# A change to a kernel

A Trainium2 kernel in raw Bass. Each change is traced through the code before it is run; then its result is given, and at the end why.

## The inputs

From the reference program:

~~~python
D_MODEL = 1024
BATCH = 1
SEQ = 256
DEPTH = 1
CHUNK = 64
D_CONV = 3 * D_MODEL // 4
CONV_WIDTH = 31
D_SSM = D_MODEL // 4
SSM_GROUP = 16
N_SSM_GROUPS = D_SSM // SSM_GROUP
SSM_STATE = 64
D_IN = 2 * D_CONV + D_SSM + 2 * D_MODEL
N_EXPERTS = 32
TOP_K = 4
D_FF_EXPERT = D_MODEL
SWIGLU_LIMIT = 7.0
SWIGLU_ALPHA = 1.702
MOE_BLOCK = 256
NORM_EPS = 1e-6
kernel_name = "hybrid_conformer_s5_moe_block"
_drawn_inputs = setup_inputs
def setup_inputs(seed: int = 0) -> dict:
    key = jax.random.key(seed)
    ks = jax.random.split(key, 32)
    f32 = jnp.float32
    L, D, G, P, H = DEPTH, D_MODEL, N_SSM_GROUPS, SSM_STATE, SSM_GROUP
    E, F = N_EXPERTS, D_FF_EXPERT
    def nrm(k, shape, scale):
        return jax.random.normal(k, shape, f32) * scale
    log_step = jax.random.uniform(ks[9], (L, G), f32, math.log(1e-3), math.log(1e-1))
    a_re = -0.5 + nrm(ks[7], (L, G, P), 0.01)
    a_im = math.pi * jnp.arange(P, dtype=f32)[None, None, :] + nrm(ks[8], (L, G, P), 0.01)
    return {
        "x": nrm(ks[0], (BATCH, SEQ, D), 1.0),
        "norm_mix_g": 1.0 + nrm(ks[1], (L, D), 0.05),
        "w_in": nrm(ks[2], (L, D, D_IN), D ** -0.5),
        "conv_w": nrm(ks[3], (L, CONV_WIDTH, D_CONV), CONV_WIDTH ** -0.5),
        "conv_b": nrm(ks[4], (L, D_CONV), 0.02),
        "conv_ln_g": 1.0 + nrm(ks[5], (L, D_CONV), 0.05),
        "conv_ln_b": nrm(ks[6], (L, D_CONV), 0.02),
        "w_conv_out": nrm(ks[10], (L, D_CONV, D), D_CONV ** -0.5),
        "ssm_a_re": a_re,
        "ssm_a_im": a_im,
        "ssm_log_step": log_step,
        "ssm_b_re": nrm(ks[11], (L, G, P, H), (2 * H) ** -0.5),
        "ssm_b_im": nrm(ks[12], (L, G, P, H), (2 * H) ** -0.5),
        "ssm_c_re": nrm(ks[13], (L, G, H, P), (2 * P) ** -0.5),
        "ssm_c_im": nrm(ks[14], (L, G, H, P), (2 * P) ** -0.5),
        "ssm_d": nrm(ks[15], (L, D_SSM), 1.0),
        "w_ssm_glu": nrm(ks[16], (L, D_SSM, D_SSM), D_SSM ** -0.5),
        "b_ssm_glu": nrm(ks[17], (L, D_SSM), 0.02),
        "w_ssm_out": nrm(ks[18], (L, D_SSM, D), D_SSM ** -0.5),
        "w_out": nrm(ks[19], (L, D, D), D ** -0.5),
        "norm_ffn_g": 1.0 + nrm(ks[20], (L, D), 0.05),
        "w_router": nrm(ks[21], (L, D, E), D ** -0.5),
        "b_router": nrm(ks[22], (L, E), 0.01),
        "w_gate_up": nrm(ks[23], (L, E, D, 2 * F), D ** -0.5),
        "b_gate_up": nrm(ks[24], (L, E, 2 * F), 0.02),
        "w_down": nrm(ks[25], (L, E, F, D), F ** -0.5),
        "b_down": nrm(ks[26], (L, E, D), 0.02),
        "norm_final_g": 1.0 + nrm(ks[27], (D,), 0.05),
    }
def setup_inputs(seed=0):
    import zlib
    import numpy as np
    out = dict(_drawn_inputs(seed))
    spreads = {}
    factors = {'conv_ln_b': 2.916,
     'ssm_a_re': 64.0,
     'b_ssm_glu': 7.726,
     'b_gate_up': 5.38,
     'b_down': 6.171,
     'ssm_a_im': 2.75,
     'ssm_b_re': 4.07,
     'ssm_b_im': 5.884,
     'ssm_c_re': 3.614,
     'ssm_c_im': 3.244}
    for name, (base, spread) in spreads.items():
        noise = np.random.default_rng([zlib.crc32(name.encode()), seed]).standard_normal(out[name].shape)
        drawn = base * np.exp(spread * noise) if base else spread * noise
        out[name] = __import__('jax').numpy.asarray(drawn.astype(out[name].dtype))
    for name, factor in factors.items():
        out[name] = (out[name] * factor).astype(out[name].dtype)
    return out
~~~

## The kernel

This version passes the check below. Parts that the changes do not touch are left out, as marked.

~~~python
import numpy as np
import concourse.bass as bass
from concourse import mybir
from contextlib import ExitStack
F32 = mybir.dt.float32
BF16 = mybir.dt.bfloat16
I32 = mybir.dt.int32
U32 = mybir.dt.uint32
ALU = mybir.AluOpType
ACT = mybir.ActivationFunctionType
AX = mybir.AxisListType
D = 1024
T = 256
TT = T // 128
KD = D // 128
DC = 768
KC = DC // 128
W = 31
DS = 256
G, P, H = 16, 64, 16
ST = G * P // 128
E = 32
TOPK = 4
FF = 1024
CAP = 64
MORE = T // CAP - 1
EPS = 1e-6
CH = 2048
SLOTS = 24
PER = 12
NCH = 15
WRING = 6
ORDER = [3, 0, 4, 1, 6, 5, 2] + list(range(7, 15))
TWO_PI = 6.283185307179586
C1 = 6.28125
C2 = float(np.float32(np.round((TWO_PI - C1) * 2 ** 20) / 2 ** 20))
C3 = float(TWO_PI - C1 - C2)
ROUND = 12582912.0
SCAN_TAPS = 4
LEVELS = 8
BLOCK_STEPS = 15
AGAIN_STEPS = 6
MORE_STEPS = MORE * BLOCK_STEPS + AGAIN_STEPS
def build(nc, x, norm_mix_g, w_in, conv_w, conv_b, conv_ln_g, conv_ln_b, w_conv_out,
# ... lines 45 to 47 left out
    with ExitStack() as ctx:
        def sb(name, shape, dt=F32):
            return ctx.enter_context(nc.sbuf_tensor(name, shape, dt))
        def sem(name):
            return ctx.enter_context(nc.semaphore(name))
        ring = sb("ring", [128, SLOTS * CH])
        def at(slot, n, off=0):
            return ring[:, slot * CH + off:slot * CH + off + n]
        def grid(ap, *dims):
            names = "abcd"[:len(dims)]
            sizes = {c: d for c, d in zip(names[1:], dims[1:])}
            return ap.rearrange(f"p ({' '.join(names)}) -> p {' '.join(names)}", **sizes)
# ... lines 60 to 75 left out
        PADT = T + W - 1
# ... lines 77 to 84 left out
        NX = len(xs)
        h2T = grid(at(18, CH), TT, KD, 128)
        gffn = at(19, D)
        lg = grid(at(19, 64, 1280), TT, E)
        sel = grid(at(19, 256, 1344), TT * TOPK, E)
        mask = grid(at(19, 64, 1600), TT, E)
        v8 = grid(at(19, 16, 1664), TT, 8)
        idx8 = grid(at(19, 16, 1680), TT, 8).bitcast(U32)
        idxf = grid(at(19, 16, 1696), TT, 8)
        pe4 = grid(at(19, 8, 1712), TT, TOPK)
        gmT = ring[0:E, 19 * CH + 1728:19 * CH + 1728 + T]
        wrt = grid(at(19, KD * E, D), KD, E)
        bdown = ring[0:E, 20 * CH:20 * CH + D]
        tri, ones = at(20, 128, 1024), at(20, 128, 1152)
        rows = sb("rows", [128, TT, D])
# ... lines 100 to 112 left out
        ident = sb("ident", [128, 128])
        iota = sb("iota", [128, T], BF16)
        rank = sb("rank", [128, TT, E + 1])
        gate = sb("gate", [128, TT, E + 1])
        pick = sb("pick", [128, TT, CAP])
        spread = sb("spread", [128, TT, 2, CAP])
        spT = sb("spT", [128, 2, TT, 128])
        biasb = sb("biasb", [96, 4 * 512], BF16)
        esel = sb("esel", [96, E + 1], BF16)
        onehot = sb("onehot", [96, 2, CAP], BF16)
        nums = sb("nums", [1, 2 * E + 1], I32)
        numf = pick[0:1, :, :].rearrange("p t s -> p (t s)")[:, 0:3 * E + 1]
        late = spread[:, :, :, :].rearrange("p t d s -> p (t d s)")
        par = late[:, 0:54]
        taps = grid(late[:, 54:54 + KC * W], KC, W)
# ... lines 128 to 134 left out
        brow = ring[0:1, 19 * CH + 1984:19 * CH + 1984 + E]
# ... lines 136 to 141 left out
        bank = [ctx.enter_context(nc.psum_tensor(f"bank{i}", [128, 512], F32)) for i in range(8)]
# ... lines 143 to 160 left out
        ffn_in = sem("ffn_in")
        down_in = sem("down_in")
# ... lines 163 to 165 left out
        dve_own = sem("dve_own")
        pool_own = sem("pool_own")
        consts = sem("consts")
# ... lines 169 to 188 left out
        win_pe = sem("win_pe")
# ... lines 190 to 215 left out
        x1_pe = sem("x1_pe")
        wout_used = sem("wout_used")
# ... lines 218 to 220 left out
        h_ready = sem("h_ready")
        h2T_pe = sem("h2T_pe")
        h2T_act = sem("h2T_act")
        h2T_dve = sem("h2T_dve")
        logits_pe = sem("logits_pe")
        top8 = sem("top8")
        probs = sem("probs")
        mask_ready = sem("mask_ready")
        cum_pe = sem("cum_pe")
        gates_ready = sem("gates_ready")
        gmT_pe = sem("gmT_pe")
        gmT_sb = sem("gmT_sb")
        bdown_pe = sem("bdown_pe")
        nums_ready = sem("nums_ready")
        biasb_ready = sem("biasb_ready")
        pick_ready = sem("pick_ready")
# ... lines 237 to 253 left out
        step = sem("step")
# ... lines 255 to 264 left out
        def _(sp):
# ... lines 266 to 275 left out
            def load_win(c):
                if c >= WRING:
                    sp.wait_ge(win_pe, c - WRING + 1)
                sp.dma_start(grid(at(c % WRING, CH), KD, 256),
                             win_v[:, :, ORDER[c] * 256:ORDER[c] * 256 + 256]).then_inc(win_in[c % WRING], 16)
# ... lines 281 to 298 left out
            def load(e, j, half):
                if j < KD:
                    src, dst = gu_v[e, j], at(half * PER + j, CH)
                else:
                    src, dst = dn_v[e, j - KD], grid(at(half * PER + j, CH), 2, D)
                sp.dma_start(dst, src).then_inc(slot_in[half * PER + j], 16)
# ... lines 305 to 337 left out
            with sp.Fori(0, E // 2 - 1) as i:
                for half in range(2):
                    e = i * 2 + half
                    with sp.If(any_more > 0):
                        over = sp.value_load(nums[0:1, bass.ds(e, 1)], min_val=0, max_val=1)
                        with sp.If(over > 0):
                            before = sp.value_load(nums[0:1, bass.ds(e + E, 1)], min_val=0, max_val=E)
                            sp.wait_ge(step, before * MORE_STEPS + MORE_STEPS)
                            sp.sem_inc(passed, 1)
                    for j in range(PER):
                        sp.wait_ge(chunk_used, e * PER + j + 1)
                        load(e + 2, j, half)
            sp.wait_ge(chunk_used, E * PER - PER)
            sp.dma_start(at(0, D), norm_final_g.unsqueeze(0).to_broadcast([128, D])).then_inc(fin_in, 16)
            for t in range(TT):
                sp.wait_ge(o_ready, t + 1)
# ... lines 354 to 356 left out
        def _(pool):
            own = [0]
            def link(ins):
                own[0] += 1
                ins.then_inc(pool_own, 1)
                pool.wait_ge(pool_own, own[0])
# ... lines 363 to 408 left out
            for k in range(LEVELS):
                L = 1 << k
# ... lines 411 to 453 left out
        def _(act):
# ... lines 455 to 474 left out
            def take(n):
                c = ORDER[n]
                src = bank[4 + n % 4][:, :]
                act.wait_ge(win_pe, n + 1)
                if c in (3, 4, 5):
                    if c > 3:
                        act.wait_ge(win_dve, c - 3)
                    s.activation(sig_a, grid(src, 2, T), ACT.Sigmoid).then_inc(win_act, 1)
                elif c == 6:
                    s.activation(uT, grid(src, 2, T), ACT.Copy).then_inc(win_act, 1)
                elif c < 11:
                    s.activation(gateC[:, 2 * (c - 7):2 * (c - 7) + 2, :], grid(src, 2, T), ACT.Sigmoid).then_inc(win_act, 1)
                else:
                    s.activation(gateS[:, 2 * (c - 11):2 * (c - 11) + 2, :], grid(src, 2, T), ACT.Sigmoid).then_inc(win_act, 1)
            def bu_copy(t):
                act.wait_ge(bu_pe, t + 1)
                if t >= 2:
                    act.wait_ge(turned, t - 1)
                s.activation(bu[t % 2], grid(bank[t % 2][:, :], 2, T), ACT.Copy).then_inc(bu_sb, 1)
# ... lines 494 to 503 left out
            bu_copy(2)
            take(7)
            bu_copy(3)
            take(8)
            bu_copy(4)
            bu_copy(5)
            take(9)
            bu_copy(6)
            take(10)
            bu_copy(7)
            act.wait_ge(tables, 1)
            for n in (11, 12, 13):
                take(n)
            act.wait_ge(y_pre, 1)
            s.activation(ygelu, yglu, ACT.Gelu_apprx_tanh).then_inc(y_gelu, 1)
# ... lines 519 to 529 left out
                s.activation(silu[:, k, :], conv[:, k, :], ACT.Silu, scale=p_lg[:, k:k + 1], bias=p_lb[:, k:k + 1])\
                    .then_inc(silu_ready, 1)
            for t in range(TT):
                act.wait_ge(*((x1_pe, 1), (wout_used, 4))[t])
                for h in range(2):
                    last = s.activation(area[:, 512 * h + 1024 * t:512 * h + 1024 * t + 512], bank[2 * t + h][:, :], ACT.Square,
                                        accum_out=ss4[:, 2 * t + h:2 * t + h + 1])
                last.then_inc(x1_sq, 1)
                act.wait_ge(var_h, t + 1)
                s.activation(rstd[:, t:t + 1], ss[:, t:t + 1], ACT.Sqrt).then_inc(std_h, 1)
            for t in range(TT):
                act.wait_ge(h2T_pe, 2 * t + 1)
                s.activation(h2T[:, t, 0:4, :], grid(bank[4 + 2 * t][:, :], 4, 128), ACT.Copy).then_inc(h2T_act, 1)
            for t in range(TT):
                act.wait_ge(top8, t + 1)
                s.activation(pe4[:, t, :], v8[:, t, 0:TOPK], ACT.Exp, bias=neg_top[:, t:t + 1],
                             accum_out=top_sum[:, t:t + 1]).then_inc(probs, 1)
            act.wait_ge(gmT_pe, 1)
            s.activation(gmT, bank[7][0:E, 0:T], ACT.Copy).then_inc(gmT_sb, 1)
            def h_row_copy():
                return s.activation(hrow, bank[6][:, :], ACT.Copy)
            def h_T_copy():
                return s.activation(heT, grid(bank[7][:, :], 4, 128), ACT.Copy)
            def a_T_copy():
                return s.activation(actT, grid(bank[7][:, :], 4, 128), ACT.Copy)
            def y_row_copy():
                return s.activation(yrow, bank[6][:, :], ACT.Copy)
            def sigmoid():
                return s.activation(sg, gc, ACT.Sigmoid, scale=1.702)
            def spread_copy():
                s.activation(spT[0:64, 0, :, :], grid(bank[6][0:64, 0:T], 2, 128), ACT.Copy)
                return s.activation(spT[64:128, 1, :, :], grid(bank[6][64:128, 0:T], 2, 128), ACT.Copy)
# ... lines 562 to 567 left out
            with act.Fori(0, E // 2) as i:
                for half in range(2):
# ... lines 570 to 582 left out
                    with act.If(any_more > 0):
                        over = act.value_load(nums[0:1, bass.ds(e, 1)], min_val=0, max_val=1)
                        with act.If(over > 0):
                            before = act.value_load(nums[0:1, bass.ds(e + E, 1)], min_val=0, max_val=E)
                            with act.Fori(0, MORE) as b:
                                o = before * MORE_STEPS + b * BLOCK_STEPS
                                act.wait_ge(step, o + 3)
                                h_row_copy().then_inc(step, 1)
                                act.wait_ge(step, o + 5)
# ... lines 592 to 596 left out
                                a_T_copy().then_inc(step, 1)
                                act.wait_ge(step, o + 14)
                                y_row_copy().then_inc(step, 1)
                            a = before * MORE_STEPS + MORE * BLOCK_STEPS
                            act.wait_ge(step, a + 3)
                            h_row_copy().then_inc(step, 1)
                            act.wait_ge(step, a + 5)
# ... lines 604 to 615 left out
        def _(dve):
            v = nc.vector
            own = [0]
            def link(ins):
                own[0] += 1
                ins.then_inc(dve_own, 1)
                dve.wait_ge(dve_own, own[0])
            def var_of_sum(n):
                return v.tensor_scalar(ss, ss, 1.0 / n, EPS, ALU.mult, ALU.add)
# ... lines 625 to 674 left out
            def gated(j):
                n = ORDER.index(j)
                dve.wait_ge(win_pe, n + 1)
                dve.wait_ge(win_act, (1, 2, 4)[j])
                v.tensor_tensor(vT[:, 2 * j:2 * j + 2, W - 1:PADT], sig_a, grid(bank[4 + n % 4][:, :], 2, T),
                                ALU.mult).then_inc(win_dve, 1)
                dve.wait_ge(win_dve, j + 1)
# ... lines 682 to 762 left out
            def row_var(t):
                link(v.tensor_tensor(ss[:, t:t + 1], ss4[:, 2 * t:2 * t + 1], ss4[:, 2 * t + 1:2 * t + 2], ALU.add))
                return v.tensor_scalar(ss[:, t:t + 1], ss[:, t:t + 1], 1.0 / D, EPS, ALU.mult, ALU.add)
            def normed(t, dst, g):
                link(v.reciprocal(rstd[:, t:t + 1], rstd[:, t:t + 1]))
                for h in range(2):
                    c = slice(h * 512, h * 512 + 512)
                    last = v.scalar_tensor_tensor(dst[:, c], bank[2 * t + h][:, :], rstd[:, t:t + 1], g[:, c], ALU.mult, ALU.mult)
                return last
            dve.wait_ge(ffn_in, 48)
            for t in range(TT):
                dve.wait_ge(x1_sq, t + 1)
                row_var(t).then_inc(var_h, 1)
                dve.wait_ge(std_h, t + 1)
                normed(t, rows[:, t, :], gffn).then_inc(h_ready, 1)
            for t in range(TT):
                dve.wait_ge(h2T_pe, 2 * t + 2)
                v.tensor_copy(h2T[:, t, 4:8, :], grid(bank[5 + 2 * t][:, :], 4, 128)).then_inc(h2T_dve, 1)
            for t in range(TT):
                dve.wait_ge(logits_pe, t + 1)
                link(v.tensor_copy(lg[:, t, :], bank[4 + 2 * t][:, 0:E]))
                link(v.max(out=v8[:, t, :], in_=lg[:, t, :]))
            for t in range(TT):
                v.tensor_scalar(neg_top[:, t:t + 1], v8[:, t, 0:1], -1.0, None, ALU.mult).then_inc(top8, 1)
            for t in range(TT):
                last = v.max_index(out=idx8[:, t, :], in_max=v8[:, t, :], in_values=lg[:, t, :])
            link(last)
            link(v.tensor_copy(idxf, idx8))
            selv = sel.rearrange("p (t k) e -> p t k e", t=TT)
            dve.wait_ge(consts, 4)
            for t in range(TT):
                last = v.tensor_tensor(selv[:, t], iota[:, 0:E].unsqueeze(1).to_broadcast([128, TOPK, E]),
                                       idxf[:, t, 0:TOPK].unsqueeze(2).to_broadcast([128, TOPK, E]), ALU.is_equal)
            link(last)
            for t in range(TT):
                last = v.tensor_reduce(mask[:, t, :], selv[:, t].rearrange("p k e -> p e k"), AX.X, ALU.add)
            last.then_inc(mask_ready, 1)
            dve.wait_ge(probs, TT)
            link(v.reciprocal(top_sum, top_sum))
            for t in range(TT):
                last = v.tensor_scalar(pe4[:, t, :], pe4[:, t, :], top_sum[:, t:t + 1], None, ALU.mult)
            link(last)
            dve.wait_ge(mask_ready, 1)
            for t in range(TT):
                last = v.tensor_tensor(selv[:, t], selv[:, t], pe4[:, t, :].unsqueeze(2).to_broadcast([128, TOPK, E]), ALU.mult)
            link(last)
            for t in range(TT):
                last = v.tensor_reduce(gate[:, t, 0:E], selv[:, t].rearrange("p k e -> p e k"), AX.X, ALU.add)
            last.then_inc(gates_ready, 1)
            dve.wait_ge(cum_pe, 1)
            link(v.scalar_tensor_tensor(rank[:, :, 0:E], grid(bank[5][:, 0:TT * E], TT, E), 1.0, mask, ALU.add, ALU.mult))
            link(v.tensor_scalar(rank[:, :, 0:E], rank[:, :, 0:E], -1.0, None, ALU.add))
            over_f, upto, before_f = numf[:, 0:E], numf[:, E + 1:2 * E + 1], numf[:, 2 * E + 1:3 * E + 1]
            link(v.tensor_scalar(over_f, bank[6][0:1, 0:E], float(CAP), None, ALU.is_gt))
            link(v.tensor_tensor_scan(upto, over_f, over_f, 0.0, ALU.add, ALU.bypass))
            link(v.tensor_tensor(before_f, upto, over_f, ALU.subtract))
            v.tensor_copy(nums[:, 0:E], over_f)
            v.tensor_copy(nums[:, E:2 * E], before_f)
            v.tensor_copy(nums[:, 2 * E:2 * E + 1], upto[:, E - 1:E]).then_inc(nums_ready, 1)
            def picks(e, slot, buf):
                for t in range(TT):
                    v.tensor_scalar(pick[:, t, :], slot, rank[:, t, bass.ds(e, 1)], None, ALU.is_equal)
                return v.tensor_copy(onehot[:, buf, :], esel[:, bass.ds(e, 1)].to_broadcast([96, CAP]))
            def spreads(e, slot):
                both = slot.unsqueeze(1).to_broadcast([128, 2, CAP])
                for t in range(TT):
                    last = v.tensor_scalar(spread[:, t, :, :], both, rank[:, t, bass.ds(e, 1)], gate[:, t, bass.ds(e, 1)],
                                           ALU.is_equal, ALU.mult)
                return last
            def clip_gate():
                return v.tensor_scalar(gc, bank[4][:, :], 7.0, None, ALU.min)
            def clip_lin():
                return v.tensor_scalar(lc, bank[5][:, :], 7.0, -7.0, ALU.min, ALU.max)
            def lin_times_gate():
                return v.scalar_tensor_tensor(lc, lc, 1.0, gc, ALU.add, ALU.mult)
            def times_sigmoid():
                return v.tensor_tensor(lc, lc, sg, ALU.mult)
            first = iota[:, 0:CAP]
            dve.wait_ge(consts, 9)
            dve.wait_ge(gmT_sb, 1)
            dve.wait_ge(nums_ready, 1)
            v.memset(yrow, 0.0).then_inc(y_row, 1)
            picks(0, first, 0).then_inc(pick_ready, 1)
            any_more = dve.value_load(nums[0:1, 2 * E:2 * E + 1], min_val=0, max_val=E)
            with dve.Fori(0, E // 2) as i:
                for half in range(2):
                    e = i * 2 + half
                    dve.wait_ge(h_pe, e + 1)
                    picks(e + 1, first, 1 - half).then_inc(pick_ready, 1)
                    dve.wait_ge(chunk_used, e * PER + KD)
                    clip_gate().then_inc(g_clip, 1)
                    clip_lin().then_inc(lin_ready, 1)
# ... lines 855 to 860 left out
                    with dve.If(any_more > 0):
                        over = dve.value_load(nums[0:1, bass.ds(e, 1)], min_val=0, max_val=1)
                        with dve.If(over > 0):
                            before = dve.value_load(nums[0:1, bass.ds(e + E, 1)], min_val=0, max_val=E)
                            with dve.Fori(0, MORE) as b:
                                o = before * MORE_STEPS + b * BLOCK_STEPS
                                slot = iota[:, bass.ds(b * CAP + CAP, CAP)]
                                dve.wait_ge(step, o + 1)
                                picks(e, slot, half)
# ... lines 870 to 874 left out
                                lin_times_gate().then_inc(step, 1)
                                dve.wait_ge(step, o + 10)
                                times_sigmoid().then_inc(step, 1)
                            a = before * MORE_STEPS + MORE * BLOCK_STEPS
                            dve.wait_ge(step, a + 1)
                            v.memset(yrow, 0.0)
                            picks(e + 1, first, 1 - half).then_inc(step, 1)
                            dve.wait_ge(step, a + 6)
                            dve.sem_inc(passed, 1)
# ... lines 884 to 890 left out
        def _(pe):
# ... lines 892 to 906 left out
            ACT_TAKES = {n: i + 1 for i, n in enumerate([0, 2, 4, 5] + list(range(7, NCH)))}
            DVE_TAKES = {1: 1, 3: 2, 6: 3}
            def freed(n):
                if n in DVE_TAKES:
                    pe.wait_ge(win_dve, DVE_TAKES[n])
                else:
                    pe.wait_ge(win_act, ACT_TAKES[n])
            def project(n):
                if n >= 4:
                    freed(n - 4)
                pe.wait_ge(win_in[n % WRING], 16 * (n // WRING + 1))
                w = grid(at(n % WRING, CH), KD, 256)
                for m in range(2):
                    for k in range(KD):
                        if n == 0 and m == 0:
                            pe.wait_ge(hT_ready, k + 1)
                        last = mm(bank[4 + n % 4][:, m * T:m * T + T], w[:, k, m * 128:m * 128 + 128], hT[:, k, :],
                                  start=(k == 0), stop=(k == KD - 1))
                last.then_inc(win_pe, 1)
            def raw_transpose(raw, b):
                for ct in range(2):
                    for ri in range(2):
                        last = tr(bank[b][:, (2 * ct + ri) * 128:(2 * ct + ri) * 128 + 128], raw[:, ct, ri, :], ident[:, :])
                last.then_inc(rawT_pe, 1)
            def bu_mm(t):
                if t >= 2:
                    pe.wait_ge(bu_sb, t - 1)
                r = slice(t % 4 * 32, t % 4 * 32 + 32)
                for ri in range(2):
                    last = mm(bank[t % 2][:, ri * T:ri * T + T], bT[r, t // 4, ri, :], uT[r, t // 4, :], start=True, stop=True)
                last.then_inc(bu_pe, 1)
            def y_mm(t):
                pe.wait_ge(states, t + 1)
                r = slice(t % 4 * 32, t % 4 * 32 + 32)
                for ri in range(2):
                    last = mm(bank[3][r, t // 4 * T:t // 4 * T + T], cT[:, t // 4, ri, r], xs[t % NX][:, ri, :],
                              start=(ri == 0), stop=(ri == 1))
                last.then_inc(y_pe, 1)
# ... lines 945 to 963 left out
                bu_mm(t)
            project(6)
            project(7)
            for n, bs, ts in ((8, (4, 5), ()), (9, (6, 7), ()), (10, (), ()), (11, (), (0, 1, 2, 3)), (12, (), (4, 5)),
                              (13, (), (6, 7))):
                for t in bs:
                    bu_mm(t)
                project(n)
                for t in ts:
                    y_mm(t)
            pe.wait_ge(consts, 8)
            pe.wait_ge(conv_done, KC)
            pe.wait_ge(bu_sb, ST)
            for k in range(KC):
                last = mm(bank[0][:, 0:T], ones, conv[:, k, :], start=(k == 0), stop=(k == KC - 1))
            last.then_inc(mean_pe, 1)
            project(14)
            pe.wait_ge(y_gelu, 1)
            pe.wait_ge(glu_in, 16)
            for m in range(2):
# ... lines 984 to 1017 left out
                    pe.wait_ge(ssm_gated, 4)
                    for n in range(4):
                        mm(bank[n][:, :], ident[:, :], x_sb[:, n // 2, n % 2 * 512:n % 2 * 512 + 512], start=True, stop=False)
            pe.wait_ge(wout_in, 16)
            for t in range(TT):
                for k in range(KD):
                    pe.wait_ge(mixed, k // 2 + 1)
                    for h in range(2):
                        last = mm(bank[2 * t + h][:, :], gateC[:, k, t * 128:t * 128 + 128], wout[:, k, h * 512:h * 512 + 512],
                                  start=False, stop=(k == KD - 1))
                    if t == 1 and k % 2:
                        last.then_inc(wout_used, 1)
                if t == 0:
                    last.then_inc(x1_pe, 1)
            pe.wait_ge(ffn_in, 48)
            for t in range(TT):
                pe.wait_ge(h_ready, t + 1)
                for k in range(KD):
                    last = tr(bank[4 + 2 * t + k // 4][:, k % 4 * 128:k % 4 * 128 + 128],
                              rows[:, t, k * 128:k * 128 + 128], ident[:, :])
                    if k % 4 == 3:
                        last.then_inc(h2T_pe, 1)
            for t in range(TT):
                pe.wait_ge(h2T_act, t + 1)
                pe.wait_ge(h2T_dve, t + 1)
                for k in range(KD):
                    mm(bank[4 + 2 * t][:, 0:E], h2T[:, t, k, :], wrt[:, k, :], start=(k == 0), stop=False)
                mm(bank[4 + 2 * t][:, 0:E], ones[0:1, :], brow[:, :], start=False, stop=True).then_inc(logits_pe, 1)
            pe.wait_ge(consts, 9)
            pe.wait_ge(mask_ready, 1)
            pe.wait_ge(top8, TT)
            mm(bank[5][:, 0:E], tri, mask[:, 0, :], start=True, stop=True)
            mm(bank[5][:, E:2 * E], ones, mask[:, 0, :], start=True, stop=False)
            mm(bank[5][:, E:2 * E], tri, mask[:, 1, :], start=False, stop=True)
            mm(bank[6][0:1, 0:E], ones[:, 0:1], mask[:, 0, :], start=True, stop=False)
            mm(bank[6][0:1, 0:E], ones[:, 0:1], mask[:, 1, :], start=False, stop=True).then_inc(cum_pe, 1)
            pe.wait_ge(gates_ready, 1)
            for t in range(TT):
                last = tr(bank[7][0:E, t * 128:t * 128 + 128], gate[:, t, 0:E], ident[:, :])
            last.then_inc(gmT_pe, 1)
            pe.wait_ge(gmT_sb, 1)
            pe.wait_ge(down_in, 16)
            for n in range(4):
                last = mm(bank[n][:, :], gmT[:, n // 2 * 128:n // 2 * 128 + 128], bdown[:, n % 2 * 512:n % 2 * 512 + 512],
                          start=False, stop=False, skip_group_check=True)
            last.then_inc(bdown_pe, 1)
            def gather():
                for t in range(TT):
                    for h in range(2):
                        last = mm(bank[6][64 * h:64 * h + 64, :], pick[:, t, :], rows[:, t, h * 512:h * 512 + 512],
                                  start=(t == 0), stop=(t == TT - 1))
                return last
            def transposes(src):
                for m in range(4):
                    last = tr(bank[7][:, m * 128:m * 128 + 128], src[:, m * 128:m * 128 + 128], ident[:, :])
                return last
            def spread_transposes():
                for t in range(TT):
                    last = tr(bank[6][:, t * 128:t * 128 + 128], spread[:, t, :, :].rearrange("p a b -> p (a b)"), ident[:, :])
                return last
# ... lines 1078 to 1093 left out
            def down(half, uses=None):
                for k in range(KD):
                    if uses is not None and k % 2 == 0:
                        pe.wait_ge(slot_in[half * PER + KD + k // 2], uses)
                    w = grid(at(half * PER + KD + k // 2, CH), 2, D)
                    for h in range(2):
                        last = mm(bank[6][64 * h:64 * h + 64, :], actT[:, k % 4, k // 4 * 64:k // 4 * 64 + 64],
                                  w[:, k % 2, h * 512:h * 512 + 512], start=(k == 0), stop=(k == KD - 1))
                    if uses is not None and k % 2:
                        last.then_inc(chunk_used, 1)
                return last
            def scatter():
                for n in range(4):
                    last = mm(bank[n][:, :], spT[:, n % 2, n // 2, :], yrow, start=False, stop=False, skip_group_check=True)
                return last
            pe.wait_ge(pick_ready, 1)
            gather().then_inc(h_pe, 1)
            pe.wait_ge(h_row, 1)
            transposes(hrow).then_inc(hT_pe, 1)
            pe.wait_ge(nums_ready, 1)
            any_more = pe.value_load(nums[0:1, 2 * E:2 * E + 1], min_val=0, max_val=E)
            with pe.Fori(0, E // 2) as i:
                for half in range(2):
                    e = i * 2 + half
                    pe.wait_ge(h_T, e + 1)
                    gate_up(half, half, i * 16 + 16)
                    pe.wait_ge(pick_ready, e + 2)
                    pe.wait_ge(y_row, e + 1)
                    gather().then_inc(h_pe, 1)
# ... lines 1123 to 1133 left out
                    with pe.If(any_more > 0):
                        over = pe.value_load(nums[0:1, bass.ds(e, 1)], min_val=0, max_val=1)
                        with pe.If(over > 0):
                            before = pe.value_load(nums[0:1, bass.ds(e + E, 1)], min_val=0, max_val=E)
                            pe.wait_ge(y_row, e + 2)
                            pe.sem_inc(passed, 1)
                            with pe.Fori(0, MORE) as b:
                                o = before * MORE_STEPS + b * BLOCK_STEPS
                                pe.wait_ge(step, o)
                                scatter().then_inc(step, 1)
                                pe.wait_ge(step, o + 2)
# ... lines 1145 to 1151 left out
                                transposes(lc).then_inc(step, 1)
                                pe.wait_ge(step, o + 13)
                                down(half).then_inc(step, 1)
                            a = before * MORE_STEPS + MORE * BLOCK_STEPS
                            pe.wait_ge(step, a)
                            scatter().then_inc(step, 1)
                            pe.wait_ge(step, a + 2)
# ... lines 1159 to 1168 left out
_INS = ["x", "norm_mix_g", "w_in", "conv_w", "conv_b", "conv_ln_g", "conv_ln_b", "w_conv_out",
# ... lines 1170 to 1172 left out
def kernel(**inputs):
    import concourse.bacc as bacc
    from concourse.bass_utils import run_bass_kernel_spmd
    nc = bacc.Bacc("TRN2", target_bir_lowering=False, num_devices=1, dynamic_dma_scratch_size=64)
    arrays = {n: np.ascontiguousarray(inputs[n]) for n in _INS}
    args = [nc.dram_tensor(n, arrays[n].shape, F32, kind="ExternalInput").ap() for n in _INS]
    out = nc.dram_tensor("out", (1, T, D), F32, kind="ExternalOutput").ap()
    build(nc, *args, out)
    r = run_bass_kernel_spmd(nc, [arrays], core_ids=[0])
    return r.results[0]["out"]
~~~

## The check

Each version is built for the chip and then run in the instruction-level simulator with its race detector on. The run must end, and the outputs must be finite and agree with the reference within bounds. A version can fail by a data race, a semaphore race, a deadlock, NaN or inf, wrong values, a read of memory that it has not written, or a refusal by the build. The simulator fills memory that was never written with NaN and refuses most reads of bytes that still belong to an earlier tile. The race detector takes semaphore waits and drains, with what follows from them, as order. Queue order serves between TensorE's matmuls and transposes, except in the row-tile case below; on another engine it does not order a compute instruction's write after an earlier compute instruction's read, whatever the distance. It also counts as data races, when nothing orders them, two engines on one PSUM bank and 32-partition quadrant, reads included; two matmuls from different row tiles of one tiling mode into one bank and quadrant; and two Pool instructions in which different Q7 cores both read or both write the same 16 partitions, the cores being counted from each operand's start partition. A wait on an engine's compute instruction covers its earlier compute instructions. Most reads of SBUF or PSUM bytes last written under another tensor's name are refused, padding included.

## Change 1, to the kernel above

~~~diff
--- before.py
+++ after.py
@@ -37,6 +37,7 @@
 C3 = float(TWO_PI - C1 - C2)
 ROUND = 12582912.0
 SCAN_TAPS = 4
+WARM = 10, 6
 LEVELS = 8
 BLOCK_STEPS = 15
 AGAIN_STEPS = 6
@@ -121,7 +122,7 @@
         esel = sb("esel", [96, E + 1], BF16)
         onehot = sb("onehot", [96, 2, CAP], BF16)
         nums = sb("nums", [1, 2 * E + 1], I32)
-        numf = pick[0:1, :, :].rearrange("p t s -> p (t s)")[:, 0:3 * E + 1]
+        numf = spread[0:1, :, :, :].rearrange("p t d s -> p (t d s)")[:, 0:3 * E + 1]
         late = spread[:, :, :, :].rearrange("p t d s -> p (t d s)")
         par = late[:, 0:54]
         taps = grid(late[:, 54:54 + KC * W], KC, W)
@@ -342,7 +343,7 @@
                         over = sp.value_load(nums[0:1, bass.ds(e, 1)], min_val=0, max_val=1)
                         with sp.If(over > 0):
                             before = sp.value_load(nums[0:1, bass.ds(e + E, 1)], min_val=0, max_val=E)
-                            sp.wait_ge(step, before * MORE_STEPS + MORE_STEPS)
+                            sp.wait_ge(step, before * MORE_STEPS + MORE_STEPS + 1)
                             sp.sem_inc(passed, 1)
                     for j in range(PER):
                         sp.wait_ge(chunk_used, e * PER + j + 1)
@@ -504,15 +505,11 @@
             bu_copy(2)
             take(7)
             bu_copy(3)
-            take(8)
-            bu_copy(4)
-            bu_copy(5)
-            take(9)
-            bu_copy(6)
-            take(10)
-            bu_copy(7)
             act.wait_ge(tables, 1)
-            for n in (11, 12, 13):
+            for n in (8, 9, 10, 11):
+                take(n)
+                bu_copy(n - 4)
+            for n in (12, 13):
                 take(n)
             act.wait_ge(y_pre, 1)
             s.activation(ygelu, yglu, ACT.Gelu_apprx_tanh).then_inc(y_gelu, 1)
@@ -530,14 +527,16 @@
                 s.activation(silu[:, k, :], conv[:, k, :], ACT.Silu, scale=p_lg[:, k:k + 1], bias=p_lb[:, k:k + 1])\
                     .then_inc(silu_ready, 1)
             for t in range(TT):
-                act.wait_ge(*((x1_pe, 1), (wout_used, 4))[t])
+                if t == 0:
+                    act.wait_ge(x1_pe, 1)
+                else:
+                    act.wait_ge(wout_used, 4)
                 for h in range(2):
                     last = s.activation(area[:, 512 * h + 1024 * t:512 * h + 1024 * t + 512], bank[2 * t + h][:, :], ACT.Square,
                                         accum_out=ss4[:, 2 * t + h:2 * t + h + 1])
                 last.then_inc(x1_sq, 1)
                 act.wait_ge(var_h, t + 1)
                 s.activation(rstd[:, t:t + 1], ss[:, t:t + 1], ACT.Sqrt).then_inc(std_h, 1)
-            for t in range(TT):
                 act.wait_ge(h2T_pe, 2 * t + 1)
                 s.activation(h2T[:, t, 0:4, :], grid(bank[4 + 2 * t][:, :], 4, 128), ACT.Copy).then_inc(h2T_act, 1)
             for t in range(TT):
@@ -585,7 +584,7 @@
                         with act.If(over > 0):
                             before = act.value_load(nums[0:1, bass.ds(e + E, 1)], min_val=0, max_val=E)
                             with act.Fori(0, MORE) as b:
-                                o = before * MORE_STEPS + b * BLOCK_STEPS
+                                o = before * MORE_STEPS + b * BLOCK_STEPS + 1
                                 act.wait_ge(step, o + 3)
                                 h_row_copy().then_inc(step, 1)
                                 act.wait_ge(step, o + 5)
@@ -597,7 +596,7 @@
                                 a_T_copy().then_inc(step, 1)
                                 act.wait_ge(step, o + 14)
                                 y_row_copy().then_inc(step, 1)
-                            a = before * MORE_STEPS + MORE * BLOCK_STEPS
+                            a = before * MORE_STEPS + MORE * BLOCK_STEPS + 1
                             act.wait_ge(step, a + 3)
                             h_row_copy().then_inc(step, 1)
                             act.wait_ge(step, a + 5)
@@ -770,39 +769,30 @@
                     last = v.scalar_tensor_tensor(dst[:, c], bank[2 * t + h][:, :], rstd[:, t:t + 1], g[:, c], ALU.mult, ALU.mult)
                 return last
             dve.wait_ge(ffn_in, 48)
+            dve.wait_ge(consts, 4)
+            selv = sel.rearrange("p (t k) e -> p t k e", t=TT)
             for t in range(TT):
                 dve.wait_ge(x1_sq, t + 1)
                 row_var(t).then_inc(var_h, 1)
                 dve.wait_ge(std_h, t + 1)
                 normed(t, rows[:, t, :], gffn).then_inc(h_ready, 1)
-            for t in range(TT):
                 dve.wait_ge(h2T_pe, 2 * t + 2)
                 v.tensor_copy(h2T[:, t, 4:8, :], grid(bank[5 + 2 * t][:, :], 4, 128)).then_inc(h2T_dve, 1)
-            for t in range(TT):
                 dve.wait_ge(logits_pe, t + 1)
                 link(v.tensor_copy(lg[:, t, :], bank[4 + 2 * t][:, 0:E]))
                 link(v.max(out=v8[:, t, :], in_=lg[:, t, :]))
-            for t in range(TT):
                 v.tensor_scalar(neg_top[:, t:t + 1], v8[:, t, 0:1], -1.0, None, ALU.mult).then_inc(top8, 1)
-            for t in range(TT):
-                last = v.max_index(out=idx8[:, t, :], in_max=v8[:, t, :], in_values=lg[:, t, :])
-            link(last)
-            link(v.tensor_copy(idxf, idx8))
-            selv = sel.rearrange("p (t k) e -> p t k e", t=TT)
-            dve.wait_ge(consts, 4)
-            for t in range(TT):
-                last = v.tensor_tensor(selv[:, t], iota[:, 0:E].unsqueeze(1).to_broadcast([128, TOPK, E]),
-                                       idxf[:, t, 0:TOPK].unsqueeze(2).to_broadcast([128, TOPK, E]), ALU.is_equal)
-            link(last)
-            for t in range(TT):
-                last = v.tensor_reduce(mask[:, t, :], selv[:, t].rearrange("p k e -> p e k"), AX.X, ALU.add)
-            last.then_inc(mask_ready, 1)
+                link(v.max_index(out=idx8[:, t, :], in_max=v8[:, t, :], in_values=lg[:, t, :]))
+                link(v.tensor_copy(idxf[:, t, :], idx8[:, t, :]))
+                link(v.tensor_tensor(selv[:, t], iota[:, 0:E].unsqueeze(1).to_broadcast([128, TOPK, E]),
+                                     idxf[:, t, 0:TOPK].unsqueeze(2).to_broadcast([128, TOPK, E]), ALU.is_equal))
+                v.tensor_reduce(mask[:, t, :], selv[:, t].rearrange("p k e -> p e k"), AX.X, ALU.add).then_inc(mask_ready, 1)
             dve.wait_ge(probs, TT)
             link(v.reciprocal(top_sum, top_sum))
             for t in range(TT):
                 last = v.tensor_scalar(pe4[:, t, :], pe4[:, t, :], top_sum[:, t:t + 1], None, ALU.mult)
             link(last)
-            dve.wait_ge(mask_ready, 1)
+            dve.wait_ge(mask_ready, TT)
             for t in range(TT):
                 last = v.tensor_tensor(selv[:, t], selv[:, t], pe4[:, t, :].unsqueeze(2).to_broadcast([128, TOPK, E]), ALU.mult)
             link(last)
@@ -812,13 +802,6 @@
             dve.wait_ge(cum_pe, 1)
             link(v.scalar_tensor_tensor(rank[:, :, 0:E], grid(bank[5][:, 0:TT * E], TT, E), 1.0, mask, ALU.add, ALU.mult))
             link(v.tensor_scalar(rank[:, :, 0:E], rank[:, :, 0:E], -1.0, None, ALU.add))
-            over_f, upto, before_f = numf[:, 0:E], numf[:, E + 1:2 * E + 1], numf[:, 2 * E + 1:3 * E + 1]
-            link(v.tensor_scalar(over_f, bank[6][0:1, 0:E], float(CAP), None, ALU.is_gt))
-            link(v.tensor_tensor_scan(upto, over_f, over_f, 0.0, ALU.add, ALU.bypass))
-            link(v.tensor_tensor(before_f, upto, over_f, ALU.subtract))
-            v.tensor_copy(nums[:, 0:E], over_f)
-            v.tensor_copy(nums[:, E:2 * E], before_f)
-            v.tensor_copy(nums[:, 2 * E:2 * E + 1], upto[:, E - 1:E]).then_inc(nums_ready, 1)
             def picks(e, slot, buf):
                 for t in range(TT):
                     v.tensor_scalar(pick[:, t, :], slot, rank[:, t, bass.ds(e, 1)], None, ALU.is_equal)
@@ -838,11 +821,16 @@
             def times_sigmoid():
                 return v.tensor_tensor(lc, lc, sg, ALU.mult)
             first = iota[:, 0:CAP]
-            dve.wait_ge(consts, 9)
-            dve.wait_ge(gmT_sb, 1)
+            picks(0, first, 0).then_inc(pick_ready, 1)
+            over_f, upto, before_f = numf[:, 0:E], numf[:, E + 1:2 * E + 1], numf[:, 2 * E + 1:3 * E + 1]
+            link(v.tensor_scalar(over_f, bank[5][0:1, 2 * E:3 * E], float(CAP), None, ALU.is_gt))
+            link(v.tensor_tensor_scan(upto, over_f, over_f, 0.0, ALU.add, ALU.bypass))
+            link(v.tensor_tensor(before_f, upto, over_f, ALU.subtract))
+            v.tensor_copy(nums[:, 0:E], over_f).then_inc(step, 1)
+            v.tensor_copy(nums[:, E:2 * E], before_f)
+            v.tensor_copy(nums[:, 2 * E:2 * E + 1], upto[:, E - 1:E]).then_inc(nums_ready, 1)
             dve.wait_ge(nums_ready, 1)
             v.memset(yrow, 0.0).then_inc(y_row, 1)
-            picks(0, first, 0).then_inc(pick_ready, 1)
             any_more = dve.value_load(nums[0:1, 2 * E:2 * E + 1], min_val=0, max_val=E)
             with dve.Fori(0, E // 2) as i:
                 for half in range(2):
@@ -863,7 +851,7 @@
                         with dve.If(over > 0):
                             before = dve.value_load(nums[0:1, bass.ds(e + E, 1)], min_val=0, max_val=E)
                             with dve.Fori(0, MORE) as b:
-                                o = before * MORE_STEPS + b * BLOCK_STEPS
+                                o = before * MORE_STEPS + b * BLOCK_STEPS + 1
                                 slot = iota[:, bass.ds(b * CAP + CAP, CAP)]
                                 dve.wait_ge(step, o + 1)
                                 picks(e, slot, half)
@@ -875,7 +863,7 @@
                                 lin_times_gate().then_inc(step, 1)
                                 dve.wait_ge(step, o + 10)
                                 times_sigmoid().then_inc(step, 1)
-                            a = before * MORE_STEPS + MORE * BLOCK_STEPS
+                            a = before * MORE_STEPS + MORE * BLOCK_STEPS + 1
                             dve.wait_ge(step, a + 1)
                             v.memset(yrow, 0.0)
                             picks(e + 1, first, 1 - half).then_inc(step, 1)
@@ -911,18 +899,19 @@
                     pe.wait_ge(win_dve, DVE_TAKES[n])
                 else:
                     pe.wait_ge(win_act, ACT_TAKES[n])
-            def project(n):
-                if n >= 4:
+            def project(n, ms=(0, 1)):
+                if n >= 4 and 0 in ms:
                     freed(n - 4)
                 pe.wait_ge(win_in[n % WRING], 16 * (n // WRING + 1))
                 w = grid(at(n % WRING, CH), KD, 256)
-                for m in range(2):
+                for m in ms:
                     for k in range(KD):
                         if n == 0 and m == 0:
                             pe.wait_ge(hT_ready, k + 1)
                         last = mm(bank[4 + n % 4][:, m * T:m * T + T], w[:, k, m * 128:m * 128 + 128], hT[:, k, :],
                                   start=(k == 0), stop=(k == KD - 1))
-                last.then_inc(win_pe, 1)
+                if 1 in ms:
+                    last.then_inc(win_pe, 1)
             def raw_transpose(raw, b):
                 for ct in range(2):
                     for ri in range(2):
@@ -964,20 +953,23 @@
                 bu_mm(t)
             project(6)
             project(7)
-            for n, bs, ts in ((8, (4, 5), ()), (9, (6, 7), ()), (10, (), ()), (11, (), (0, 1, 2, 3)), (12, (), (4, 5)),
-                              (13, (), (6, 7))):
+            for n, bs, ts in ((8, (4,), ()), (9, (5,), ()), (10, (6,), ()), (11, (7,), (0, 1, 2, 3)), (12, (), (4, 5)),
+                              (13, (), ())):
                 for t in bs:
                     bu_mm(t)
                 project(n)
                 for t in ts:
                     y_mm(t)
+            project(14, (0,))
+            y_mm(6)
+            y_mm(7)
             pe.wait_ge(consts, 8)
             pe.wait_ge(conv_done, KC)
             pe.wait_ge(bu_sb, ST)
             for k in range(KC):
                 last = mm(bank[0][:, 0:T], ones, conv[:, k, :], start=(k == 0), stop=(k == KC - 1))
             last.then_inc(mean_pe, 1)
-            project(14)
+            project(14, (1,))
             pe.wait_ge(y_gelu, 1)
             pe.wait_ge(glu_in, 16)
             for m in range(2):
@@ -1018,7 +1010,24 @@
                     pe.wait_ge(ssm_gated, 4)
                     for n in range(4):
                         mm(bank[n][:, :], ident[:, :], x_sb[:, n // 2, n % 2 * 512:n % 2 * 512 + 512], start=True, stop=False)
+            def h2_transposes(t):
+                pe.wait_ge(h_ready, t + 1)
+                for k in range(KD):
+                    last = tr(bank[4 + 2 * t + k // 4][:, k % 4 * 128:k % 4 * 128 + 128],
+                              rows[:, t, k * 128:k * 128 + 128], ident[:, :])
+                    if k % 4 == 3:
+                        last.then_inc(h2T_pe, 1)
+            def logits(t):
+                pe.wait_ge(h2T_act, t + 1)
+                pe.wait_ge(h2T_dve, t + 1)
+                for k in range(KD):
+                    mm(bank[4 + 2 * t][:, 0:E], h2T[:, t, k, :], wrt[:, k, :], start=(k == 0), stop=False)
+                mm(bank[4 + 2 * t][:, 0:E], ones[0:1, :], brow[:, :], start=False, stop=True).then_inc(logits_pe, 1)
+            def stay_warm(n):
+                for _ in range(n):
+                    mm(bank[5][:, 0:128], ident[:, :], ident[:, :], start=True, stop=True)
             pe.wait_ge(wout_in, 16)
+            pe.wait_ge(ffn_in, 48)
             for t in range(TT):
                 for k in range(KD):
                     pe.wait_ge(mixed, k // 2 + 1)
@@ -1027,40 +1036,30 @@
                                   start=False, stop=(k == KD - 1))
                     if t == 1 and k % 2:
                         last.then_inc(wout_used, 1)
+                    if (t, k) == (1, 3):
+                        h2_transposes(0)
+                    if (t, k) == (1, 5):
+                        logits(0)
                 if t == 0:
                     last.then_inc(x1_pe, 1)
-            pe.wait_ge(ffn_in, 48)
-            for t in range(TT):
-                pe.wait_ge(h_ready, t + 1)
-                for k in range(KD):
-                    last = tr(bank[4 + 2 * t + k // 4][:, k % 4 * 128:k % 4 * 128 + 128],
-                              rows[:, t, k * 128:k * 128 + 128], ident[:, :])
-                    if k % 4 == 3:
-                        last.then_inc(h2T_pe, 1)
-            for t in range(TT):
-                pe.wait_ge(h2T_act, t + 1)
-                pe.wait_ge(h2T_dve, t + 1)
-                for k in range(KD):
-                    mm(bank[4 + 2 * t][:, 0:E], h2T[:, t, k, :], wrt[:, k, :], start=(k == 0), stop=False)
-                mm(bank[4 + 2 * t][:, 0:E], ones[0:1, :], brow[:, :], start=False, stop=True).then_inc(logits_pe, 1)
+            stay_warm(WARM[0])
+            h2_transposes(1)
+            logits(1)
+            stay_warm(WARM[1])
             pe.wait_ge(consts, 9)
-            pe.wait_ge(mask_ready, 1)
-            pe.wait_ge(top8, TT)
+            pe.wait_ge(mask_ready, TT)
             mm(bank[5][:, 0:E], tri, mask[:, 0, :], start=True, stop=True)
             mm(bank[5][:, E:2 * E], ones, mask[:, 0, :], start=True, stop=False)
             mm(bank[5][:, E:2 * E], tri, mask[:, 1, :], start=False, stop=True)
-            mm(bank[6][0:1, 0:E], ones[:, 0:1], mask[:, 0, :], start=True, stop=False)
-            mm(bank[6][0:1, 0:E], ones[:, 0:1], mask[:, 1, :], start=False, stop=True).then_inc(cum_pe, 1)
+            mm(bank[5][0:1, 2 * E:3 * E], ones[:, 0:1], mask[:, 0, :], start=True, stop=False)
+            mm(bank[5][0:1, 2 * E:3 * E], ones[:, 0:1], mask[:, 1, :], start=False, stop=True).then_inc(cum_pe, 1)
             pe.wait_ge(gates_ready, 1)
             for t in range(TT):
                 last = tr(bank[7][0:E, t * 128:t * 128 + 128], gate[:, t, 0:E], ident[:, :])
             last.then_inc(gmT_pe, 1)
-            pe.wait_ge(gmT_sb, 1)
-            pe.wait_ge(down_in, 16)
-            for n in range(4):
-                last = mm(bank[n][:, :], gmT[:, n // 2 * 128:n // 2 * 128 + 128], bdown[:, n % 2 * 512:n % 2 * 512 + 512],
+            def down_bias(n):
+                return mm(bank[n][:, :], gmT[:, n // 2 * 128:n // 2 * 128 + 128], bdown[:, n % 2 * 512:n % 2 * 512 + 512],
                           start=False, stop=False, skip_group_check=True)
-            last.then_inc(bdown_pe, 1)
             def gather():
                 for t in range(TT):
                     for h in range(2):
@@ -1106,11 +1105,17 @@
                 for n in range(4):
                     last = mm(bank[n][:, :], spT[:, n % 2, n // 2, :], yrow, start=False, stop=False, skip_group_check=True)
                 return last
+            pe.wait_ge(gmT_sb, 1)
+            pe.wait_ge(down_in, 16)
+            down_bias(0)
+            down_bias(1)
             pe.wait_ge(pick_ready, 1)
             gather().then_inc(h_pe, 1)
+            down_bias(2)
             pe.wait_ge(h_row, 1)
+            pe.wait_ge(nums_ready, 1)
             transposes(hrow).then_inc(hT_pe, 1)
-            pe.wait_ge(nums_ready, 1)
+            down_bias(3).then_inc(bdown_pe, 1)
             any_more = pe.value_load(nums[0:1, 2 * E:2 * E + 1], min_val=0, max_val=E)
             with pe.Fori(0, E // 2) as i:
                 for half in range(2):
@@ -1138,7 +1143,7 @@
                             pe.wait_ge(y_row, e + 2)
                             pe.sem_inc(passed, 1)
                             with pe.Fori(0, MORE) as b:
-                                o = before * MORE_STEPS + b * BLOCK_STEPS
+                                o = before * MORE_STEPS + b * BLOCK_STEPS + 1
                                 pe.wait_ge(step, o)
                                 scatter().then_inc(step, 1)
                                 pe.wait_ge(step, o + 2)
@@ -1152,7 +1157,7 @@
                                 transposes(lc).then_inc(step, 1)
                                 pe.wait_ge(step, o + 13)
                                 down(half).then_inc(step, 1)
-                            a = before * MORE_STEPS + MORE * BLOCK_STEPS
+                            a = before * MORE_STEPS + MORE * BLOCK_STEPS + 1
                             pe.wait_ge(step, a)
                             scatter().then_inc(step, 1)
                             pe.wait_ge(step, a + 2)
~~~

### Trace

1. Hunks in order.
- `WARM = 10, 6` is a new constant.
- `numf` moves from `pick` to `spread`.
- SP's `step` wait gains 1.
- ACT reorders takes 8 to 11 and `bu_copy` 4 to 7, and moves the `tables` wait earlier.
- ACT merges the square/sqrt loop with the h2T copy loop.
- ACT's `o` and `a` gain 1.
- DVE merges norm, h2T copy, logits and mask per `t`; `mask_ready` now counts to 2.
- DVE moves the `numf` chain after `picks(0)`, reads bank 5 columns 64:96 instead of bank 6, adds one `step` increment, and drops its waits on `consts` 9 and `gmT_sb`.
- DVE's `o` and `a` gain 1.
- PE splits `project(14)` and moves `y_mm` and `bu_mm` calls.
- PE interleaves `h2_transposes(0)` and `logits(0)` into the t=1 output projection, adds `stay_warm` on bank 5, and waits for `ffn_in` earlier.
- PE moves the counts to bank 5 and interleaves `down_bias`.
- PE's `o` and `a` gain 1.

2. Is the `step` offset consistent? The new increment is `v.tensor_copy(nums[:, 0:E], over_f).then_inc(step, 1)`, so the base is 1. With `before` = 0, PE waits for `o` = 1, scatters to 2, and DVE waits `o+1` = 2. MORE = 3, so MORE_STEPS = 51. At `before` = 0, `a` = 46, the overflow ends at 52, and SP waits 0 + 51 + 1 = 52. At `before` = 1, `o` starts at 52. Some waits inside the blocks are left out, but the bases `o` and `a` are changed on ACT, DVE and PE alike. PE, DVE and ACT form those values from `nums`, whose last copy raises `nums_ready` after the `step` increment. No wait there can confuse the base increment with a later one.

3. Is `numf` in `spread` safe? It takes 97 of 256 columns of partition 0. Earlier `par` and `taps` share those bytes. The silu reads of `p_lg` and the convolution precede `mixed`, which PE consumes before `x1_pe`; ACT squares and DVE's `x1_sq` wait follow. `over_f`, `upto` and `before_f` are written under `spread` and linked before their reads. `dve.wait_ge(nums_ready, 1)` covers the three copies before any `spreads` overwrites them. `picks(0)` now writes `pick`, which no longer overlaps `numf`.

4. What did the dropped DVE waits protect? `picks(0)` reads `iota`, `rank` and `esel`. PE waits `consts` 9 before the matmul that raises `cum_pe`, and DVE waits `cum_pe`, so the constants stay ordered. `gmT_sb` orders ACT's read of bank 7; DVE touches only `pick`, `onehot`, `spread`, `nums` and `yrow` before the loop, and its first loop wait is `h_pe` 1, given after PE's `gmT_sb` wait. The placement of `yrow` is left out, but all 24 ring slots belong to expert weights, and DVE has both `x1_sq` counts.

5. ACT and PE in the input projection.
- PE: `bu_mm(4)` needs `bu_sb` 3 and `project(8)` needs win_act 3.
- `bu_mm(5)` needs `bu_sb` 4, from `bu_copy(3)`. `bu_mm(6)` needs 5, from `bu_copy(4)` after `take(8)` (win_pe 9, already given).
- `bu_mm(7)` needs 6, after `take(9)` (win_pe 10).
- `bu_copy(7)` follows `take(11)`, win_pe 12, which PE gives before its first `y_mm`. No cycle.
- `project(14, (0,))` calls `freed(10)`: win_act 8, which `take(10)` gives.
- The second half reuses bank 6 with no other user between, and `win_pe` rises once.
- `y_mm(6)` and `y_mm(7)` still precede PE's `y_gelu` wait.
- The producer of `tables` is left out. It is now awaited before `bu_copy(4)`, so it must not depend on that copy; no printed line says it does.

6. Does the interleaved t=1 projection deadlock?
- PE at t=0 waits `mixed` up to 4, so no `mixed` is outstanding at t=1. `x1_pe` is raised before t=1.
- ACT squares banks 0 and 1, DVE raises `var_h`, ACT `std_h`, DVE `h_ready` 1, and PE at (1,3) transposes into banks 4 and 5.
- ACT waits `h2T_pe` 1 and DVE 2; both copies feed `logits(0)` at (1,5).
- PE then reaches `wout_used` 4, freeing ACT for t=1; DVE does the t=0 routing and waits `x1_sq` 2.
- For t=1 the counts are `h_ready` 2, `h2T_pe` 3 and 4, `h2T_act` 2, `h2T_dve` 2.
- The early `ffn_in` 48 wait would hang only if SP issued those loads behind `x1_pe` or `wout_used`; SP's lines are left out and nothing printed shows that.

7. Bank conflicts there? PE writes banks 2 and 3 while ACT and DVE read 0 and 1. `logits(0)` overwrites bank 4 after `h2T_act` 1. `stay_warm` writes bank 5 after `logits(0)` waited `h2T_dve` 1, DVE's last read of bank 5. DVE's `lg` copy of bank 4 runs against PE on banks 2, 3 and 5. The later `stay_warm(6)` also finds bank 5 without a reader. Full 128-row matmuls stay in queue order, as the Trainium skill's PSUM page says of matmul writes.

8. Is the earlier write of `h2T` (slot 18) safe against PE's reads of `wout` and `gateC` at k = 4 to 7? Their placement is left out, so this cannot be closed from the allocation. `lg`, `idx8` and `sel` lie in slot 19 beside `gffn`, already loaded by then, so slot 19 is free; slot 18 remains open without a visible overlap.

9. Counts in bank 5. Three groups, columns 0:32, 32:64 and 64:96. A `start=True` clears written-bits over the bank and quadrant, not data (PSUM page), and each earlier group is finished. The third group ends with `cum_pe`. DVE reads rank columns and then row 0 columns 64:96. PE's next bank-5 write is presumably in `gate_up`, partly left out, whose result `clip_lin` reads; PE waits `nums_ready` before the loop, and that follows the DVE read.

10. Routing values. Per `t`, `lg`, `v8`, `idx8`, `idxf` and `selv` are linked step by step. Masks raise `mask_ready` to 2; PE and DVE both wait TT, so `selv` is multiplied only after both reductions. ACT takes `top8` 1 and 2, and `probs` reaches 2. `neg_top` is per column. The arithmetic is unchanged.

11. `down_bias`. Banks 0 to 3 were last read by `normed`; `gates_ready` and `gmT_sb` come later. All four run once, before the loop's scatters. `gather` into bank 6 follows `pick_ready`, which follows DVE's last bank 6 read; ACT's read preceded `logits(1)`. `transposes(hrow)` writes bank 7 after `gmT_sb`. `bdown_pe` is raised by the last one, after all reads of `bdown` and `gmT`.

12. Weighing: no printed line yields a failure. The riskiest new access is DVE's bank 5 count read beside PE, closed by `pe.wait_ge(nums_ready, 1)`. Unseen placement of slot 18's earlier tenants, the SP order of `ffn_in` and the source of `tables` leave some doubt. The forecast is a pass.

Verdict before the run: it passes the check (chance of passing: 76 in 100).

### Result

The version passed the check.

## Why change 1 passed

A near version failed with a data race:

~~~text
PsumBankConflict: PSUM bank conflict (core 0): DVE READ(bank7) and the earlier PE WRITE(bank7) both use PSUM bank 7, partitions 0-31, and nothing orders them: the earlier instruction is PE instruction #478 and engine DVE is only synchronized with PE instructions through #476.
Prior Instruction I-2656 :  PE Matmult out=[dt.float32@bank7_set+128:[[512, 32], [1, 128]]] in=[dt.float32@ident_set:[[128, 128], [1, 128]], dt.float32@gate_set+33:[[66, 128], [1, 32]]] start_tensor_calc=True stop_tensor_calc=True is_transpose=True tile_size=(128, 32) tile_position=(0, 0)  update:S[gmT_pe]++1
[cut]
~~~

From that version to this one (the hunks that bear on the fault; 5 others are left out):

~~~diff
--- before.py
+++ after.py
@@ -824,5 +824,5 @@
             picks(0, first, 0).then_inc(pick_ready, 1)
             over_f, upto, before_f = numf[:, 0:E], numf[:, E + 1:2 * E + 1], numf[:, 2 * E + 1:3 * E + 1]
-            link(v.tensor_scalar(over_f, bank[7][0:1, T:T + E], float(CAP), None, ALU.is_gt))
+            link(v.tensor_scalar(over_f, bank[5][0:1, 2 * E:3 * E], float(CAP), None, ALU.is_gt))
             link(v.tensor_tensor_scan(upto, over_f, over_f, 0.0, ALU.add, ALU.bypass))
             link(v.tensor_tensor(before_f, upto, over_f, ALU.subtract))
@@ -1048,6 +1052,6 @@
             mm(bank[5][:, E:2 * E], ones, mask[:, 0, :], start=True, stop=False)
             mm(bank[5][:, E:2 * E], tri, mask[:, 1, :], start=False, stop=True)
-            mm(bank[7][0:1, T:T + E], ones[:, 0:1], mask[:, 0, :], start=True, stop=False)
-            mm(bank[7][0:1, T:T + E], ones[:, 0:1], mask[:, 1, :], start=False, stop=True).then_inc(cum_pe, 1)
+            mm(bank[5][0:1, 2 * E:3 * E], ones[:, 0:1], mask[:, 0, :], start=True, stop=False)
+            mm(bank[5][0:1, 2 * E:3 * E], ones[:, 0:1], mask[:, 1, :], start=False, stop=True).then_inc(cum_pe, 1)
             pe.wait_ge(gates_ready, 1)
             for t in range(TT):
~~~

The easiest break was where the expert counts sit in PSUM. DVE now reads them after `picks(0, first, 0)`, with `dve.wait_ge(cum_pe, 1)` as its last printed wait on PE. That wait covers the matmul that raises `cum_pe` and PE's earlier work, not the transposes `tr(bank[7][0:E, t * 128:t * 128 + 128], ...)` issued after `gates_ready`.

In the near version the counts were at `bank[7][0:1, T:T + E]`. The message names a DVE read of bank 7, partitions 0-31, against the PE transpose that updates `gmT_pe`: different columns, same bank and quadrant, DVE synchronized only through PE #476. The change also drops `dve.wait_ge(gmT_sb, 1)`, which would have covered those transposes.

Here the read is `bank[5][0:1, 2 * E:3 * E]`. After `cum_pe`, the printed PE lines write bank 7 (`gmT`, `transposes(hrow)`), banks 0 to 3 (`down_bias`) and bank 6 (`gather`), and `pe.wait_ge(nums_ready, 1)` stands before the loop. `nums_ready` follows the linked read.

The deciding rule is bank by quadrant, columns irrelevant: it is in the message and on the PSUM page. In the kernel before the change the counts were in bank 6 and DVE read them before raising `pick_ready`, which `gather()` awaits.

On a chip. No chip run of this version is shown, and a pass in the simulator leaves that open.

The trace in hindsight. Step 9 decided it, with step 12 naming the same read and line; step 9 left the next bank 5 write in `gate_up` as "presumably", since it is partly left out.

Step 4 is false in "DVE touches only" its list of SBUF buffers: before the loop DVE's count read, which follows the place of the dropped waits, also touches PSUM bank 5, the very class of access the near version failed on. The step's "its first loop wait is `h_pe` 1" holds.

Step 11's "follows DVE's last bank 6 read" holds: that read is the `lg` copy of t = 1, from `bank[4 + 2 * t]`.

Steps 5, 6 and 8 left the source of `tables`, the `ffn_in` loads and slot 18's earlier tenants open on left-out lines; the pass settles these for the check.

To carry over. When a PSUM read is moved later on its engine or a wait is dropped, list the other engines' reads and writes of that bank and quadrant after the last awaited instruction, whatever columns they use.
